# A change to a kernel

A Trainium2 kernel in raw Bass. Each change is traced through the code before it is run; then its result is given, and at the end why.

## The inputs

From the reference program:

~~~python
D_MODEL = 1024
BATCH = 1
SEQ = 256
DEPTH = 2
N_META = 16
A_HEADS = 8
A_HEAD_DIM = 64
KV_LATENT = 128
IDX_HEADS = 8
IDX_DIM = 64
TOPK_MAX = 256
Q_BLOCK = 128
R_HEADS = 4
R_QK_DIM = 64
R_V_DIM = 128
R_CHUNK = 128
ROPE_BASE = 10000.0
N_EXPERTS = 64
N_GROUPS = 8
TOP_GROUPS = 4
TOP_K = 8
D_EXPERT = 256
D_SHARED = 256
ROUTE_SCALE = 2.5
MOE_BLOCK = 128
DN_ALPHA = (2 * DEPTH) ** 0.25
DN_BETA = (8 * DEPTH) ** -0.25
EPS = 1e-6
IN_COLS = (A_HEADS * A_HEAD_DIM, KV_LATENT, IDX_HEADS * IDX_DIM, IDX_DIM, IDX_HEADS,
           R_HEADS * R_QK_DIM, R_HEADS * R_QK_DIM, R_HEADS * R_V_DIM, R_HEADS * R_V_DIM)
D_IN = sum(IN_COLS)
SPLIT_POINTS = tuple(int(v) for v in np.cumsum(IN_COLS)[:-1])
V_COL_START = SPLIT_POINTS[6]
V_COL_END = SPLIT_POINTS[7]
MIX_WIDTH = A_HEADS * A_HEAD_DIM + R_HEADS * R_V_DIM
kernel_name = "hymba_dsa_retnet_deepnorm_moe"
_drawn_inputs = setup_inputs
def setup_inputs(seed: int = 0) -> dict:
    key = jax.random.key(seed)
    ks = jax.random.split(key, 24)
    L = DEPTH
    def nrm(k, shape, scale):
        return jax.random.normal(k, shape, jnp.float32) * scale
    x = nrm(ks[0], (BATCH, SEQ, D_MODEL), 1.0)
    meta_tokens = nrm(ks[1], (N_META, D_MODEL), 1.0)
    w_in = nrm(ks[2], (L, D_MODEL, D_IN), D_MODEL ** -0.5)
    w_in = w_in.at[:, :, V_COL_START:V_COL_END].multiply(DN_BETA)
    w_uk = nrm(ks[3], (L, A_HEADS, A_HEAD_DIM, KV_LATENT), KV_LATENT ** -0.5)
    w_uv = nrm(ks[4], (L, A_HEADS, KV_LATENT, A_HEAD_DIM), KV_LATENT ** -0.5 * DN_BETA)
    kv_norm_w = 1.0 + nrm(ks[5], (L, KV_LATENT), 0.02)
    ret_norm_w = 1.0 + nrm(ks[6], (L, R_HEADS * R_V_DIM), 0.02)
    w_o = nrm(ks[7], (L, MIX_WIDTH, D_MODEL), MIX_WIDTH ** -0.5 * DN_BETA)
    ln1_g = 1.0 + nrm(ks[8], (L, D_MODEL), 0.02)
    ln1_b = nrm(ks[9], (L, D_MODEL), 0.02)
    w_router = nrm(ks[10], (L, D_MODEL, N_EXPERTS), D_MODEL ** -0.5)
    router_bias = nrm(ks[11], (L, N_EXPERTS), 0.01)
    w_gate = nrm(ks[12], (L, N_EXPERTS, D_MODEL, D_EXPERT), D_MODEL ** -0.5)
    w_up = nrm(ks[13], (L, N_EXPERTS, D_MODEL, D_EXPERT), D_MODEL ** -0.5)
    w_down = nrm(ks[14], (L, N_EXPERTS, D_EXPERT, D_MODEL), D_EXPERT ** -0.5 * DN_BETA)
    ws_gate = nrm(ks[15], (L, D_MODEL, D_SHARED), D_MODEL ** -0.5)
    ws_up = nrm(ks[16], (L, D_MODEL, D_SHARED), D_MODEL ** -0.5)
    ws_down = nrm(ks[17], (L, D_SHARED, D_MODEL), D_SHARED ** -0.5 * DN_BETA)
    ln2_g = 1.0 + nrm(ks[18], (L, D_MODEL), 0.02)
    ln2_b = nrm(ks[19], (L, D_MODEL), 0.02)
    return {"x": x, "meta_tokens": meta_tokens, "w_in": w_in, "w_uk": w_uk, "w_uv": w_uv,
            "kv_norm_w": kv_norm_w, "ret_norm_w": ret_norm_w, "w_o": w_o,
            "ln1_g": ln1_g, "ln1_b": ln1_b, "w_router": w_router, "router_bias": router_bias,
            "w_gate": w_gate, "w_up": w_up, "w_down": w_down,
            "ws_gate": ws_gate, "ws_up": ws_up, "ws_down": ws_down,
            "ln2_g": ln2_g, "ln2_b": ln2_b}
def setup_inputs(seed=0):
    import zlib
    import numpy as np
    out = dict(_drawn_inputs(seed))
    spreads = {}
    factors = {'kv_norm_w': 8.0, 'ret_norm_w': 3.068}
    for name, (base, spread) in spreads.items():
        noise = np.random.default_rng([zlib.crc32(name.encode()), seed]).standard_normal(out[name].shape)
        drawn = base * np.exp(spread * noise) if base else spread * noise
        out[name] = __import__('jax').numpy.asarray(drawn.astype(out[name].dtype))
    for name, factor in factors.items():
        out[name] = (out[name] * factor).astype(out[name].dtype)
    return out
~~~

## The kernel

This version passes the check below. Parts that the changes do not touch are left out, as marked.

~~~python
from contextlib import ExitStack
import numpy as np
import concourse.bass as bass
from concourse import mybir
F32 = mybir.dt.float32
I32 = mybir.dt.int32
ALU = mybir.AluOpType
ACT = mybir.ActivationFunctionType
AX = mybir.AxisListType.X
D = 1024
SEQ = 256
DEPTH = 2
META = 16
T = META + SEQ
# ... lines 15 to 17 left out
R_HEADS, R_QK, R_V = 4, 64, 128
E, GROUPS, TOP_GROUPS = 64, 8, 4
F = 256
# ... lines 21 to 23 left out
KC = D // 128
CHUNKS = [(0, 16), (16, 128), (144, 128)]
KEYS = [16, 144, 272]
CAP = 64
EXTRA = 4
ROUNDS = 1 + EXTRA
PAIRS = E // 2
ROW = D + E
# ... lines 32 to 38 left out
QUERIES = [[0, 1, 2], [1, 2]]
FIRST = [0, META]
def tally(rows):
    at, tables = 0, []
# ... lines 43 to 70 left out
NORMS = [(0, 0), (0, 1), (1, 0), (1, 1)]
NORM_ORDER = dict(TURN_ORDER)
NORM_ORDER[(1, 1)] = [1, 2]
NORM = dict(zip(NORMS, tally([NORM_ORDER[i] for i in NORMS])))
NORM_HALF = dict(zip(NORMS[:3], tally([[n for n in NORM_ORDER[i] if n] for i in NORMS[:3]])))
# ... lines 76 to 80 left out
SUM_BANKS = [(4,), (0, 1), (2, 3)]
EXTRA_SUMS = [EXTRA * 5, EXTRA * 9]
SCORED = [3, 5]
SHARED = tally([[1, 2] + ([0] if l == 0 else []) for l in range(DEPTH)])
# ... lines 85 to 95 left out
LATENT = [[(0, [0])] + [(g + 1, list(range(1 + 4 * g, 5 + 4 * g))) for g in range(4)],
# ... lines 97 to 100 left out
N_CONST = sum(n for _, n in CONSTS)
def shape_constants():
    p = np.arange(128)
    c = {"ident": np.eye(128), "ones": np.ones((128, 128)), "alpha": ALPHA * np.eye(128)}
    half = R_QK // 2
# ... lines 106 to 123 left out
def decoder_kernel(nc, a, out):
    ctx = ExitStack()
    with ctx:
        def sb(name, shape, dt=F32):
            return ctx.enter_context(nc.sbuf_tensor(name, shape, dt))
        def sem(name):
            return ctx.enter_context(nc.semaphore(name))
        bank = [ctx.enter_context(nc.psum_tensor(f"bank{i}", [128, 512], F32)) for i in range(8)]
        ring = sb("ring", [128, 6, 4096])
        const = sb("const", [128, N_CONST])
        h_tok = sb("h_tok", [128, 3, D])
        hT = sb("hT", [128, KC, T])
        ln_par = sb("ln_par", [128, 2, D])
# ... lines 137 to 165 left out
        def carve(sizes):
            at, views = 0, {}
# ... lines 168 to 197 left out
        xhat = [region[:, at:at + 3072].rearrange("p (b n) -> p b n", b=3) for at in (9143, 9192)]
        mo = carve([("xg", 2 * ROW), ("xgT", 2 * 1024), ("y", 2 * 1024), ("selg", 2 * T), ("left", T),
# ... lines 200 to 206 left out
        xg = mo["xg"].rearrange("p (b n) -> p b n", b=2)
# ... lines 208 to 220 left out
        k, at = {}, 0
# ... lines 222 to 230 left out
        const_in = sem("const_in")
# ... lines 232 to 238 left out
        ws_down_in = sem("ws_down_in")
        ws_gate_up_in = sem("ws_gate_up_in")
        ln_par_in = sem("ln_par_in")
# ... lines 242 to 295 left out
        xhat_act = sem("xhat_act")
        xhat_dve = sem("xhat_dve")
        h_ready_tok = sem("h_ready_tok")
        hT_turned = sem("hT_turned")
        hT_act = sem("hT_act")
        hT_dve = sem("hT_dve")
# ... lines 302 to 307 stand in the diff
        score_ready = sem("score_ready")
        chosen_ready = sem("chosen_ready")
        gates_ready = sem("gates_ready")
        chosen_turned = sem("chosen_turned")
        left_ready = sem("left_ready")
        list_step = sem("list_step")
# ... lines 314 to 316 left out
        count_ready = sem("count_ready")
        shared_done = sem("shared_done")
        shared_sig = sem("shared_sig")
        hid_ready = sem("hid_ready")
        hid_turned = sem("hid_turned")
        shared_ready = sem("shared_ready")
# ... lines 323 to 328 left out
        scattered = sem("scattered")
# ... lines 330 to 361 left out
        def meta_quads(b, cols, rows=META):
            return [bank[b][32 * q:32 * q + rows, 0:cols] for q in range(4)]
        block = ctx.enter_context(nc.Block())
        @block.sync
        def _(sp):
# ... lines 367 to 369 left out
            def load_key(l):
                for c0, c1, at in KEY_PARTS:
                    src = w_in_v[l:l + 1, :, :, c0:c1].rearrange("l p k n -> (l p) k n")
                    sp.dma_start(in_slot(KEY)[:, :, at:at + c1 - c0], src).then_inc(w_in_in[KEY], 16)
# ... lines 374 to 399 left out
            sp.dma_start(const[:, 0:128], a["consts"][:, 0:128]).then_inc(ident_in, 16)
            sp.dma_start(h_tok[:, 1, :], x_v[:, 0, :]).then_inc(h_in[1], 16)
            load_in(0, V, 0, 4)
            sp.dma_start(h_tok[:, 2, :], x_v[:, 1, :]).then_inc(h_in[2], 16)
            load_in(0, V, 4, KC, v_rest_in)
            sp.dma_start(h_tok[0:META, 0, :], a["meta_tokens"]).then_inc(h_in[0], 16)
# ... lines 406 to 408 left out
            for l in range(DEPTH):
# ... lines 410 to 422 left out
                sp.dma_start(wsd, wsd_v[l:l + 1].rearrange("l p j n -> (l p) j n")).then_inc(ws_down_in, 16)
# ... lines 424 to 431 left out
                if l == 0:
                    sp.dma_start(h_rows[0:META, D:ROW], gates[0:META, 0, :]).then_inc(gates_stored, 16)
# ... lines 434 to 449 left out
                if l + 1 < DEPTH:
                    with sp.Else():
                        def skip_rounds(s):
                            sp.wait_ge(slot_in[s], (l * ROUNDS + 1) * 256)
                            sp.sem_inc(slot_in[s], 256 * EXTRA)
                        load_next_in(l + 1, l * ROUNDS, skip_rounds)
            for n in (1, 2):
                sp.wait_ge(out_ready, n)
                sp.dma_start(out_v[:, n - 1, :], h_tok[:, n, :]).then_inc(out_stored, 16)
            sp.wait_ge(out_stored, 32)
        @block.tensor
        def _(pe):
            ident = k["ident"]
            mm = pe.matmul
            def turn_h(event, n):
                t0, w = CHUNKS[n]
                if event == "start":
                    pe.wait_ge(h_in[n], 16)
                    rows = h_tok[0:w, n, :].rearrange("t (p k) -> t k p", k=KC)
                else:
                    pe.wait_ge(xhat_act, NORM[event][n])
                    if n:
                        pe.wait_ge(xhat_dve, NORM_HALF[event][n])
                    rows = xhat[event[1]][0:w, n, :].rearrange("t (p k) -> t k p", k=KC)
                for half, b in enumerate(TURN_BANKS[event][n]):
                    per = KC if n == 0 else 4
                    for j in range(per):
                        last = pe.transpose(bank[b][:, j * w:(j + 1) * w], rows[:, half * 4 + j, :], ident[0:w, 0:w])
# ... lines 478 to 482 left out
            def turn_lists(g):
                hold_here(pe, list_step, g * (CAP // 4) + CAP // 4)
                own = ident[0:64, 0:64].rearrange("p (q e) -> p e q", e=2)
                for e in range(2):
                    last = mm(bank[7][64 * e:64 * e + 64, 0:PAIRS], mo["list"][0:64, :], own[:, e, :], start=True, stop=True)
                last.then_inc(list_turned, 1)
            def scatter(l, u, n, half, stop=False):
                if n == 0:
                    for q, o in enumerate(meta_quads(SUM_BANKS[0][0], 256)):
                        last = mm(o, selg[:, u, 0:META], y_sb[:, u, q * 256:(q + 1) * 256], start=False, stop=stop,
                                  skip_group_check=True)
                else:
                    t0, w = CHUNKS[n]
# ... lines 496 to 502 stand in the diff
                    rows = xg[:, u, 0:D].rearrange("s (p k) -> s k p", k=KC)
                    for j in range(4):
                        last = pe.transpose(bank[7][:, j * 128:(j + 1) * 128], rows[:, 4 * part + j, :], ident)
                    last.then_inc((xta_done, xtb_done)[part], 1)
# ... lines 507 to 511 left out
                def two_pairs(i, first=False, final=False):
                    for u in range(2):
# ... lines 514 to 533 left out
                            pe.wait_ge(ht_ready, g * 32 + p)
                        if not ends:
                            pe.wait_ge(gathered[1 - u], past * (16 * 16) + ((i + u) * 16 + 16))
                            turn_x(1 - u, 0)
                        if not opens:
# ... lines 539 to 549 stand in the diff
                        for j in range(2):
                            last = pe.transpose(bank[7][:, j * 128:(j + 1) * 128], mo["h"][:, j * 128:(j + 1) * 128], ident)
                        last.then_inc(ht_done, 1)
                        if not opens:
# ... lines 554 to 559 stand in the diff
                        for half in range(2):
                            if not opens or half:
                                pe.wait_ge(y_ready, g * 64 + p * 2 + half)
                            for j in range(2):
                                for e in range(2):
                                    last = mm(bank[6][64 * e:64 * e + 64, :],
                                              mo["h2"][:, j * 128 + 64 * e:j * 128 + 64 * e + 64],
                                              w[:, e, j, half * 512:(half + 1) * 512], start=(j == 0), stop=(j == 1))
# ... lines 568 to 573 stand in the diff
                two_pairs(PAIRS // 2 - 1, final=True)
                pe.reg_add(rounds_run, rounds_run, 1)
            def last_sums(l, r, done, value):
                pe.wait_ge(y_ready, (l * ROUNDS + r) * 64 + 64)
                pe.wait_ge(selg_ready, (l * ROUNDS + r) * 32 + 32)
                for n, half in SUM_ORDER[l]:
                    scatter(l, 1, n, half, stop=True).then_inc(done, 1)
                hold_here(pe, done, value)
                pe.sem_inc(scattered, 1)
# ... lines 583 to 585 left out
            for l in range(DEPTH):
                before = "start" if l == 0 else (l - 1, 1)
                lo = FIRST[l]
# ... lines 589 to 593 left out
                def project_tokens(name, k0=0, k1=KC):
# ... lines 595 to 597 left out
                    for kk in range(k0, k1):
# ... lines 599 to 602 left out
                        else:
                            for q, o in enumerate(meta_quads(b, 128, 32)):
# ... lines 605 to 703 left out
                def out_latent(at, group, members):
                    n, cols = jobs[members[0]][0], 128 * len(members)
                    pe.wait_ge(prob_copied, jb + members[-1] + 1)
                    if at >= 2:
                        pe.wait_ge(olat_ready, LATENT_BASE[l] + at - 1)
# ... lines 709 to 766 left out
                def ret_values(n):
                    t0, w = CHUNKS[n]
                    b = bank[RET_BANK[n]]
                    if n == 0:
                        for h in range(R_HEADS):
                            rows = slice(32 * h, 32 * h + 32)
# ... lines 773 to 820 left out
                for n, half in MIXED[l]:
                    project_out(n, half, range(4, KC)).then_inc(mix_done, 1)
# ... lines 823 to 847 left out
                def turn_hidden(n):
                    t0, w = CHUNKS[n]
                    pe.wait_ge(hid_ready, SHARED[l][n])
# ... lines 851 to 860 left out
                turn_scores(QUERIES[l][:-1], 0)
# ... lines 862 to 869 left out
                pe.wait_ge(const_in, 16)
                pe.wait_ge(chosen_ready, l + 1)
                ch = rows3["chosen"]
                for n in QUERIES[l]:
                    t0, w = CHUNKS[n]
                    pe.transpose(bank[4][0:64, t0:t0 + w], ch[0:w, n, :], ident[0:w, 0:w])
                for n in QUERIES[l]:
                    last = mm(bank[4][:, 448:512], k["ones"][0:CHUNKS[n][1], :], ch[0:CHUNKS[n][1], n, :],
                              start=(n == QUERIES[l][0]), stop=(n == 2))
# ... lines 879 to 882 left out
                def open_sums(n):
                    t0, w = CHUNKS[n]
                    if n == 0:
                        for q, o in enumerate(meta_quads(SUM_BANKS[0][0], 256)):
                            mm(o, k["alpha"][0:w, 0:w], h_tok[0:w, 0, q * 256:(q + 1) * 256], start=True, stop=False,
                               skip_group_check=True)
                    else:
# ... lines 890 to 926 stand in the diff
                        hold_here(pe, ht_ready, (l * ROUNDS + r) * 32)
                        turn_lists(l * ROUNDS + r)
                        round_(l, r)
                        last_sums(l, r, extra_done, EXTRA_SUMS[0] * l + r * len(SUM_ORDER[l]))
                if l + 1 < DEPTH:
                    with pe.Else():
                        for s, per in ((gates_used, 32), (gu_done, 32), (xta_done, 32), (xtb_done, 32), (ht_done, 32),
                                       (y_done, 64), (list_turned, 1)):
                            pe.wait_ge(s, l * (ROUNDS * per) + per)
                            pe.sem_inc(s, EXTRA * per)
                        pe.sem_inc(extra_done, EXTRA_SUMS[l])
                        pe.wait_ge(scattered, l * SCATTERS + 33)
                        pe.sem_inc(scattered, EXTRA * 32)
        @block.scalar
        def _(act):
            def copy(o, i, s):
                act.activation(o, i, ACT.Copy).then_inc(s, 1)
            def rows_to_features(event, n):
# ... lines 945 to 951 left out
                for kk in range(4):
                    last = act.activation(hT[:, kk, t0:t0 + w], b[:, kk * w:(kk + 1) * w], ACT.Identity,
                                          scale=ln_gT[:, ph, l, kk:kk + 1], bias=ln_bT[:, ph, l, kk:kk + 1])
                last.then_inc(hT_act, 1)
            def normalise(l, ph, n):
                act.wait_ge(ln_shift_ready, NORM[(l, ph)][n])
                w = CHUNKS[n][1]
                scale, bias = ln_rstd[0:w, n:n + 1], ln_shift[0:w, n:n + 1]
# ... lines 960 to 967 left out
                last.then_inc(xhat_act, 1)
# ... lines 969 to 982 left out
            def round_(l, r):
                g = l * ROUNDS + r
                def turned(q, u):
                    act.wait_ge(xta_done, g * 32 + q + 1)
                    act.activation(xgT[:, u, 0:4, :], bank[7][:, :].rearrange("p (k s) -> p k s", k=4), ACT.Copy)\
                        .then_inc(xta_ready, 1)
                def two_pairs(i, first=False, final=False):
                    for u in range(2):
                        p = i * 2 + u
                        if not (first and u == 0):
                            act.wait_ge(ha_ready, g * 32 + p)
                        act.wait_ge(gu_done, g * 32 + p + 1)
                        act.activation(mo["sg"], bank[5][:, 0:F], ACT.Sigmoid).then_inc(sig_ready, 1)
                        if not (final and u == 1):
                            turned(p + 1, 1 - u)
                        if not (first and u == 0):
                            act.wait_ge(scattered, l * SCATTERS + r * 32 + p)
                        for half in range(2):
                            act.wait_ge(y_done, g * 64 + p * 2 + half + 1)
                            act.activation(y_sb[:, u, half * 512:(half + 1) * 512], bank[6][:, :], ACT.Copy)\
                                .then_inc(y_ready, 1)
                turned(0, 0)
                two_pairs(0, first=True)
                with act.Fori(1, PAIRS // 2 - 1) as i:
                    two_pairs(i)
                two_pairs(PAIRS // 2 - 1, final=True)
            rows_to_features("start", 1)
            rows_to_features("start", 2)
            for l in range(DEPTH):
# ... lines 1012 to 1037 left out
                if l:
                    act.wait_ge(h_ready_tok, NORM[(l - 1, 1)][0])
# ... lines 1040 to 1063 left out
                def probs(m):
                    n, h = jobs[m]
                    at = next(j for j, (_, members) in enumerate(LATENT[l]) if m in members)
                    group, members = LATENT[l][at]
                    act.wait_ge(prob_turned, jb + m + 1)
                    if at >= 2 and m == members[0]:
                        act.wait_ge(olat_done, LATENT_BASE[l] + at - 1)
# ... lines 1071 to 1074 left out
                    else:
                        act.activation(pT[:, group % 2, 1:n + 1, c:c + 128],
                                       b[:, 128:(n + 1) * 128].rearrange("p (j q) -> p j q", j=n),
                                       ACT.Copy).then_inc(prob_copied, 1)
# ... lines 1079 to 1081 left out
                for m in range(len(jobs) + 3):
# ... lines 1083 to 1087 left out
                    if 1 <= m <= len(jobs):
                        x = job_probs(m - 1)
                        act.wait_ge(inv_ready, jb + m)
                        act.activation(x, x, ACT.Copy, scale=row_inv[:, m - 1:m]).then_inc(prob_ready, 1)
# ... lines 1092 to 1095 left out
                for j, n in enumerate((1, 2, 0)):
# ... lines 1097 to 1116 left out
                    act.wait_ge(ret_turned, RET[l][n])
                    turned = bank[RET_BANK[n]][:, 0:512 if n else 128].rearrange("p (c t) -> p c t", c=4)
                    copy(qkT[:, :, t0:t0 + w], turned[:, :, 0:w], ret_mix)
                def router_rows(t0, t1, part):
                    act.wait_ge(router_sums, l * 2 + part + 1)
# ... lines 1122 to 1128 stand in the diff
                layer_norm(l, 0, lambda: router_rows(lo, 144, 0))
# ... lines 1130 to 1135 stand in the diff
                    w = CHUNKS[n][1]
                    if n:
                        act.activation(hidden[n], bank[7 - n][:, 0:F], ACT.Sigmoid).then_inc(shared_sig, 1)
                    else:
                        for q in range(2):
                            last = act.activation(hidden[0][0:w, q * 128:(q + 1) * 128], bank[7][32 * q:32 * q + w, 256:384], ACT.Sigmoid)
                        last.then_inc(shared_sig, 1)
                def hidden_features(n):
                    t0, w = CHUNKS[n]
                    act.wait_ge(hid_turned, SHARED[l][n])
                    b, c0 = (bank[7 - n], 0) if n else (bank[7], 384)
                    copy(hsT[:, :, t0:t0 + w], b[:, c0:c0 + 2 * w].rearrange("p (j t) -> p j t", j=2), shared_ready)
# ... lines 1148 to 1151 left out
                for n in SHARED[l]:
                    hidden_features(n)
                hold_here(act, count_ready, l + 1)
                most = act.value_load(count_i[0:1, 0:1], min_val=0, max_val=T)
                round_(l, 0)
                with act.If(most > CAP):
                    with act.Fori(1, ROUNDS) as r:
                        round_(l, r)
                if l + 1 < DEPTH:
                    with act.Else():
                        for s, per in ((sig_ready, 32), (xta_ready, 32), (y_ready, 64)):
                            act.wait_ge(s, l * (ROUNDS * per) + per)
# ... lines 1164 to 1166 left out
        def _(dve):
            steps = [0]
            def step(ins):
                steps[0] += 1
                ins.then_inc(dve_step, 1)
            def after_steps():
                dve.wait_ge(dve_step, steps[0])
# ... lines 1174 to 1196 left out
            def part_stats(l, ph, n, half):
                w = CHUNKS[n][1]
                dve.wait_ge(mix_done if ph == 0 else sums_done, (MIXED if ph == 0 else SUMMED)[l][(n, half)])
# ... lines 1200 to 1219 left out
            def close_stats(l, ph, n):
                w = CHUNKS[n][1]
                parts = 4 if n == 0 and ph == 1 else 2
                after_steps()
                step(dve.bn_aggr(ln_mv[0:w, n, :], ln_stats[0:w, n, 0:parts, :].rearrange("p a b -> p (a b)")))
                after_steps()
                dve.tensor_scalar(ln_var[0:w, n:n + 1], ln_mv[0:w, n, 1:2], EPS, None, ALU.add).then_inc(ln_var_ready, 1)
            def stats(l, ph, n):
                for half in range(2 if n else 1):
                    part_stats(l, ph, n, half)
                close_stats(l, ph, n)
            def shift(l, ph, n):
                w = CHUNKS[n][1]
                dve.wait_ge(ln_rstd_ready, NORM[(l, ph)][n])
                dve.tensor_scalar(ln_shift[0:w, n:n + 1], ln_mv[0:w, n, 0:1], ln_rstd[0:w, n:n + 1], -1.0, ALU.mult, ALU.mult)\
                    .then_inc(ln_shift_ready, 1)
            def normalise(l, ph, n):
                src = h_tok[:, n, 512:D] if ph == 0 else bank[SUM_BANKS[n][1]][:, :]
                dve.tensor_scalar(xhat[ph][:, n, 512:D], src, ln_mv[:, n, 0:1], ln_rstd[:, n:n + 1], ALU.subtract, ALU.mult)\
                    .then_inc(xhat_dve, 1)
            def finish(l, ph, n):
                w = CHUNKS[n][1]
                dve.wait_ge(ln_par_in, (2 * l + ph + 1) * 32)
                dve.wait_ge(xhat_act, NORM[(l, ph)][n])
                if n:
                    dve.wait_ge(xhat_dve, NORM_HALF[(l, ph)][n])
                step(dve.tensor_tensor(h_tok[0:w, n, :], xhat[ph][0:w, n, :], ln_par[0:w, 0, :], ALU.mult))
                after_steps()
                dve.tensor_tensor(h_tok[0:w, n, :], h_tok[0:w, n, :], ln_par[0:w, 1, :], ALU.add).then_inc(h_ready_tok, 1)
            def mixer_norm(l):
                if l == 0:
                    stats(l, 0, 0)
                    shift(l, 0, 0)
                stats(l, 0, 1)
                if l == 0:
# ... lines 1255 to 1269 stand in the diff
                shift(l, 1, 1)
                normalise(l, 1, 1)
                part_stats(l, 1, 2, 1)
                close_stats(l, 1, 2)
# ... lines 1274 to 1280 left out
                for n in (1, 2, 0):
                    finish(l, 1, n)
            def last_norm(l):
                def centre(n):
                    dve.wait_ge(ln_par_in, (2 * l + 2) * 32)
                    for half, b in enumerate(SUM_BANKS[n]):
                        cols = slice(half * 512, (half + 1) * 512)
                        step(dve.scalar_tensor_tensor(xhat[1][:, n, cols], bank[b][:, :], ln_mv[:, n, 0:1], ln_par[:, 0, cols],
                                                      ALU.subtract, ALU.mult))
                def scale(n):
                    dve.wait_ge(ln_rstd_ready, NORM[(l, 1)][n])
                    after_steps()
                    dve.scalar_tensor_tensor(h_tok[:, n, :], xhat[1][:, n, :], ln_rstd[:, n:n + 1], ln_par[:, 1, :],
                                             ALU.mult, ALU.add).then_inc(out_ready, 1)
# ... lines 1295 to 1297 left out
                scale(1)
                centre(2)
                scale(2)
            def make_lists(l, g, j0=0, j1=CAP // 8):
                left = mo["left"][0:64, FIRST[l]:T]
                for j in range(j0, j1):
                    eight = mo["list"][0:64, 8 * j:8 * j + 8]
                    dve.max(eight, left).then_inc(list_step, 1)
# ... lines 1306 to 1311 stand in the diff
                dve.tensor_scalar(mo["idf"], bank[7][:, 0:PAIRS], -1.0, None, ALU.mult).then_inc(idf_ready, 1)
                dve.wait_ge(idf_ready, g + 1)
            def round_(l, r, extra, shared_hidden=None):
                g = l * ROUNDS + r
                lo = FIRST[l]
                def turned(q, u):
                    dve.wait_ge(xtb_done, g * 32 + q + 1)
                    dve.tensor_copy(xgT[:, u, 4:8, :], bank[7][:, :].rearrange("p (k s) -> p k s", k=4)).then_inc(xtb_ready, 1)
                def read_gate(q, u):
                    dve.scalar_tensor_tensor(mo["gpair"], xg[:, u, bass.ds(D + q * 2, 2)], 1.0, k["half"], ALU.mult, ALU.mult,
                                             accum_out=mo["gsel"][:, u:u + 1]).then_inc(gate_read, 1)
                if extra:
                    hold_here(dve, gather_over, g)
# ... lines 1325 to 1331 stand in the diff
                    for u in range(2):
                        p = i * 2 + u
                        dve.wait_ge(gate_read, g * 32 + p + 1)
                        dve.wait_ge(scattered, l * SCATTERS + r * 32 + p)
                        dve.tensor_scalar(selg[:, u, lo:T], k["iota_t"][:, lo:T], mo["idf"][:, bass.ds(p, 1)],
                                          mo["gsel"][:, u:u + 1], ALU.is_equal, ALU.mult).then_inc(selg_ready, 1)
                        dve.wait_ge(sig_ready, g * 32 + p + 1)
                        dve.tensor_tensor(mo["ha"], mo["sg"], bank[5][:, 0:F], ALU.mult).then_inc(ha_ready, 1)
                        dve.wait_ge(gu_done, g * 32 + p + 1)
                        dve.wait_ge(ht_done, g * 32 + p)
                        dve.wait_ge(ha_ready, g * 32 + p + 1)
                        dve.tensor_tensor(mo["h"], mo["ha"], bank[5][:, F:2 * F], ALU.mult).then_inc(h_ready, 1)
                        if not (final and u == 1):
                            turned(p + 1, 1 - u)
                            read_gate(p + 1, 1 - u)
                        dve.wait_ge(ht_done, g * 32 + p + 1)
                        dve.tensor_copy(mo["h2"], bank[7][:, 0:F]).then_inc(ht_ready, 1)
                with dve.Fori(0, PAIRS // 2 - 1) as i:
                    two_pairs(i)
                two_pairs(PAIRS // 2 - 1, final=True)
            step(dve.memset(ssq[:], 1.0))
            step(dve.memset(ret_mv[:], 1.0))
            after_steps()
            for n in (1, 2, 0):
                rows_to_features("start", n)
            for l in range(DEPTH):
                lo = FIRST[l]
# ... lines 1359 to 1363 left out
                dve.tensor_scalar(wi[:, 1:3, :], bank[6][:, 72:216].rearrange("p (c n) -> p c n", c=2)[:, :, 64:72],
                                  I_HEADS ** -0.5, None, ALU.mult).then_inc(wi_ready, 1)
# ... lines 1366 to 1369 left out
                dve.tensor_scalar(ckv_var[:, :], ssq[:, :], 1.0 / LAT, EPS, ALU.mult, ALU.add).then_inc(ckv_var_ready, 1)
# ... lines 1371 to 1373 left out
                for n, (t0, w) in enumerate(CHUNKS):
                    dve.scalar_tensor_tensor(ckv[0:w, n, :], bank[7][0:w, n * 128:(n + 1) * 128], ckv_rstd[0:w, n:n + 1],
                                             kvn_w[0:w, :], ALU.mult, ALU.mult).then_inc(ckv_ready, 1)
# ... lines 1377 to 1379 left out
                def choose(n, first):
                    K = KEYS[n]
                    wk = work[:, 0:K]
                    for h in range(I_HEADS):
# ... lines 1384 to 1386 left out
                        dve.scalar_tensor_tensor(wk, rl[:, m % 2, 0:K], wi[:, n, h:h + 1], causal[n] if h == 0 else wk,
                                                 ALU.mult, ALU.add).then_inc(index_added, 1)
# ... lines 1389 to 1398 left out
                dve.wait_ge(const_in, 16)
# ... lines 1400 to 1404 left out
                for m in range(len(jobs) + 4):
# ... lines 1406 to 1420 left out
                    for at, (group, members) in enumerate(LATENT[l]):
                        if members[-1] == m - 4:
                            n = jobs[members[0]][0]
                            dve.wait_ge(olat_done, LATENT_BASE[l] + at + 1)
# ... lines 1425 to 1453 left out
                def ret_gate(n):
# ... lines 1455 to 1461 left out
                    dve.tensor_tensor(o, o, g_, ALU.mult).then_inc(ret_ready, 1)
# ... lines 1463 to 1476 left out
                dve.wait_ge(score_ready, SCORED[l])
# ... lines 1478 to 1501 left out
                step(dve.tensor_tensor(cubes["biased"], cubes["biased"], part["rank"].unsqueeze(3).to_broadcast([128, nq, 8, 8]),
                                       ALU.add))
                after_steps()
                for n in QUERIES[l]:
                    step(dve.max(best8[:, :], s3["biased"][:, n, :]))
                    after_steps()
                    step(dve.match_replace(s3["picked"][:, n, :], best8[:, :], s3["biased"][:, n, :], TAKEN))
                    after_steps()
                dve.tensor_scalar(part["chosen"], part["picked"], -2e38, None, ALU.is_le).then_inc(chosen_ready, 1)
                dve.wait_ge(chosen_ready, l + 1)
                step(dve.tensor_tensor(part["tmp"], part["score"], part["chosen"], ALU.mult))
                after_steps()
                gsum, ginv = mo["gsum"][:, own_chunks], mo["ginv"][:, own_chunks]
                step(dve.tensor_reduce(gsum, part["tmp"], AX, ALU.add))
                after_steps()
                step(dve.reciprocal(ginv, gsum))
                after_steps()
                dve.scalar_tensor_tensor(gates[:, own_chunks, :], part["tmp"], ROUTE_SCALE,
                                         ginv.unsqueeze(2).to_broadcast([128, nq, E]), ALU.mult, ALU.mult)\
                    .then_inc(gates_ready, 1)
                def shared_hidden(n):
                    dve.wait_ge(shared_sig, SHARED[l][n])
                    w = CHUNKS[n][1]
                    if n:
                        parts = [(hidden[n], bank[7 - n][:, 0:F], bank[7 - n][:, F:2 * F])]
                    else:
                        parts = [(hidden[0][0:w, q * 128:(q + 1) * 128], bank[7][32 * q:32 * q + w, 256:384],
                                  bank[7][32 * (q + 2):32 * (q + 2) + w, 256:384]) for q in range(2)]
                    for o, g, _ in parts:
                        step(dve.tensor_tensor(o, o, g, ALU.mult))
                    after_steps()
# ... lines 1533 to 1552 stand in the diff
                    hold_here(dve, extra_done, EXTRA_SUMS[l])
                if l + 1 < DEPTH:
                    with dve.Else():
                        for s, per in ((selg_ready, 32), (gate_read, 32), (ha_ready, 32), (h_ready, 32), (xtb_ready, 32),
                                       (ht_ready, 32), (list_step, CAP // 4), (ids_ready, 1), (idf_ready, 1)):
                            dve.wait_ge(s, l * (ROUNDS * per) + per)
# ... lines 1559 to 1563 left out
        def _(pool):
            steps = [0]
            def step(ins):
                steps[0] += 1
                ins.then_inc(pool_step, 1)
            def after_steps():
                pool.wait_ge(pool_step, steps[0])
# ... lines 1571 to 1573 left out
            after_steps()
# ... lines 1575 to 1582 left out
            def load_ln(l, g_, b_):
                for j, src in enumerate((a[g_], a[b_])):
                    pool.dma_start(ln_par[:, j, :], src[l:l + 1, :].partition_broadcast(128)).then_inc(ln_par_in, 16)
            def layer_norm(l, ph):
                for n in NORM_ORDER[(l, ph)]:
                    w = CHUNKS[n][1]
# ... lines 1589 to 1594 stand in the diff
                for q in range(PAIRS):
                    u = q % 2
                    if q >= 2:
                        hold_here(pool, xtb_done, g * 32 + q - 1)
                        hold_here(pool, gate_read, g * 32 + q - 1)
                    pool.indirect_dma_start(out=xg[:, u, :], out_offset=None, in_=h_rows,
                                            in_offset=bass.IndirectOffsetOnAxis(ap=rank_i[:, q:q + 1], axis=0),
                                            bounds_check=T - 1, oob_is_err=False).then_inc(gathered[u], 16)
                    if q == 3 and between:
                        between()
                pool.wait_ge(gathered[1], pool.snap(rounds_run) * (16 * 16) + 16 * 16)
                pool.sem_inc(gather_over, 1)
                pool.reg_add(rounds_run, rounds_run, 1)
            pool.wait_ge(v_rest_in, 16)
            pool.dma_start(const[:, 128:N_CONST], a["consts"][:, 128:N_CONST]).then_inc(const_in, 16)
            load_mix(0)
            for ph, (g_, b_) in enumerate((("ln1_g", "ln1_b"), ("ln2_g", "ln2_b"))):
# ... lines 1612 to 1617 left out
            for l in range(DEPTH):
# ... lines 1619 to 1621 left out
                pool.wait_ge(const_in, 16)
                for j, n in enumerate((1, 2, 0)):
# ... lines 1624 to 1630 left out
                    for s in range(2):
                        step(pool.tensor_tensor(xa[:, :, s, :], x[:, :, s, :], cs, ALU.mult))
                        step(pool.tensor_tensor(xb[:, :, s, :], x[:, :, 1 - s, :], sn, ALU.mult))
                    after_steps()
                    step(pool.tensor_tensor(x[:, :, 0, :], xa[:, :, 0, :], xb[:, :, 0, :], ALU.subtract))
                    pool.tensor_tensor(x[:, :, 1, :], xa[:, :, 1, :], xb[:, :, 1, :], ALU.add).then_inc(rot_ready, 1)
                    pool.wait_ge(rot_ready, l * 3 + j + 1)
                    after_steps()
                pool.wait_ge(small_mix, l * 64 + 64)
                pool.wait_ge(retn_w0_in, 16)
                for n in RET_ORDER[l]:
                    w, cols, weight = (CHUNKS[n][1], 4 * R_V, retn_w) if n else (128, R_V, retn_w0)
                    pool.wait_ge(gate_sig, RET[l][n])
                    pool.tensor_tensor(gate[0:w, n, 0:cols], gate[0:w, n, 0:cols], sg_tmp[0:w, 0:cols], ALU.mult).then_inc(gate_mul, 1)
                    pool.wait_ge(gate_mul, RET[l][n])
                    pool.tensor_tensor(gate[0:w, n, 0:cols], gate[0:w, n, 0:cols], weight[0:w, :], ALU.mult).then_inc(gate_ready, 1)
                    pool.wait_ge(ret_var_ready, RET[l][n])
# ... lines 1648 to 1661 stand in the diff
                    load_mix(l + 1)
                    load_moe(l + 1)
                round_(l, 0, load_next if l + 1 < DEPTH else None)
                hold_here(pool, count_ready, l + 1)
                most = pool.value_load(count_i[0:1, 0:1], min_val=0, max_val=T)
                with pool.If(most > CAP):
                    with pool.Fori(1, ROUNDS) as r:
                        round_(l, r)
# ... lines 1670 to 1673 left out
                if l + 1 < DEPTH:
                    pool.wait_ge(h_ready_tok, NORM[(l, 1)][0])
# ... lines 1676 to 1695 left out
~~~

## The check

Each version is built for the chip and then run in the instruction-level simulator with its race detector on. The run must end, and the outputs must be finite and agree with the reference within bounds. A version can fail by a data race, a semaphore race, a deadlock, NaN or inf, wrong values, a read of memory that it has not written, or a refusal by the build. The simulator fills memory that was never written with NaN and refuses most reads of bytes that still belong to an earlier tile.

## Change 1, to the kernel above

~~~diff
--- before.py
+++ after.py
@@ -302,6 +302,7 @@
         h_stored = sem("h_stored")
         gates_stored = sem("gates_stored")
         moe_clear = sem("moe_clear")
+        rows_clear = sem("rows_clear")
         router_sums = sem("router_sums")
         router_copied = sem("router_copied")
         router_done = sem("router_done")
@@ -496,7 +497,7 @@
                     last = mm(bank[SUM_BANKS[n][half]][0:w, :], selg[:, u, t0:t0 + w], y_sb[:, u, half * 512:(half + 1) * 512],
                               start=False, stop=stop, skip_group_check=True)
                 return last
-            def round_(l, r):
+            def round_(l, r, shared_piece=None):
                 g = l * ROUNDS + r
                 past = pe.snap(rounds_run)
                 def turn_x(u, part):
@@ -539,11 +540,15 @@
                             pe.wait_ge(y_ready, g * 64 + p * 2)
                             pe.wait_ge(selg_ready, g * 32 + p)
                             scatter(l, 1 - u, 1, 0)
+                        elif shared_piece:
+                            shared_piece(0)
                         if not ends:
                             pe.wait_ge(xta_ready, g * 32 + p + 2)
                             turn_x(1 - u, 1)
                         if not opens:
                             scatter(l, 1 - u, 1, 1)
+                        elif shared_piece:
+                            shared_piece(1)
                         pe.wait_ge(h_ready, g * 32 + p + 1)
                         if not ends:
                             pe.wait_ge(xtb_ready, g * 32 + p + 2)
@@ -554,6 +559,8 @@
                             scatter(l, 1 - u, 2, 0)
                             if l == 0:
                                 scatter(l, 1 - u, 0, 0)
+                        elif shared_piece:
+                            shared_piece(2)
                         pe.wait_ge(ht_ready, g * 32 + p + 1)
                         pe.wait_ge(slot_in[base + 2], arrived)
                         w = ring[:, base + 2, :].rearrange("p (e j n) -> p e j n", e=2, j=2)
@@ -568,6 +575,8 @@
                             last.then_inc(y_done, 1)
                             if half == 0 and not opens:
                                 scatter(l, 1 - u, 2, 1).then_inc(scattered, 1)
+                            elif half == 0 and shared_piece:
+                                shared_piece(3).then_inc(scattered, 1)
                 two_pairs(0, first=True)
                 with pe.Fori(1, PAIRS // 2 - 1) as i:
                     two_pairs(i)
@@ -890,37 +899,41 @@
                         for half, b in enumerate(SUM_BANKS[n]):
                             mm(bank[b][:, :], k["alpha"], h_tok[:, n, half * 512:(half + 1) * 512], start=True, stop=False,
                                skip_group_check=True)
-                def shared_down(n):
+                def shared_down(n, pieces):
                     t0, w = CHUNKS[n]
                     pe.wait_ge(shared_ready, SHARED[l][n])
-                    if n == 0:
-                        parts = [(o, q * 256, 256) for q, o in enumerate(meta_quads(SUM_BANKS[0][0], 256))]
-                    else:
-                        parts = [(bank[b][0:w, :], half * 512, 512) for half, b in enumerate(SUM_BANKS[n])]
-                    for j in range(2):
+                    for at in pieces:
+                        if n == 0:
+                            j, parts = at, [(o, q * 256, 256) for q, o in enumerate(meta_quads(SUM_BANKS[0][0], 256))]
+                        else:
+                            j, half = at // 2, at % 2
+                            parts = [(bank[SUM_BANKS[n][half]][0:w, :], half * 512, 512)]
                         for o, c0, cols in parts:
                             last = mm(o, hsT[:, j, t0:t0 + w], wsd[:, j, c0:c0 + cols], start=False, stop=False,
                                       skip_group_check=True)
                     return last
+                pe.wait_ge(score_ready, SCORED[l])
+                turn_lists(l * ROUNDS)
                 pe.wait_ge(h_ready_tok, NORM[(l, 0)][2])
-                pe.wait_ge(ws_down_in, l * 16 + 16)
+                pe.wait_ge(count_ready, l + 1)
                 open_sums(1)
                 turn_hidden(1)
                 open_sums(2)
                 turn_hidden(2)
-                shared_down(1)
-                pe.wait_ge(score_ready, SCORED[l])
-                turn_lists(l * ROUNDS)
+                pe.wait_ge(ws_down_in, l * 16 + 16)
+                shared_down(1, range(4))
                 if l == 0:
                     turn_hidden(0)
                     open_sums(0)
-                last = shared_down(2)
-                if l == 0:
-                    last = shared_down(0)
-                last.then_inc(scattered, 1)
                 hold_here(pe, count_ready, l + 1)
                 most = pe.value_load(count_i[0:1, 0:1], min_val=0, max_val=T)
-                round_(l, 0)
+                pe.wait_ge(shared_ready, SHARED[l][QUERIES[l][0] if l == 0 else 2])
+                def shared_piece(at):
+                    last = shared_down(2, [at])
+                    if l == 0 and at >= 2:
+                        last = shared_down(0, [at - 2])
+                    return last
+                round_(l, 0, shared_piece)
                 last_sums(l, 0, sums_done, SUMMED[l][SUM_ORDER[l][-1]])
                 with pe.If(most > CAP):
                     with pe.Fori(1, ROUNDS) as r:
@@ -1122,7 +1135,7 @@
                     copy(mo["logitT"][0:E, t0:t1], bank[4][0:E, t0:t1], router_copied)
                 def scores(ns, part):
                     act.wait_ge(router_done, l * 2 + part + 1)
-                    act.wait_ge(moe_clear, l * 2 + 2)
+                    act.wait_ge(moe_clear, l + 1)
                     for n in ns:
                         w = CHUNKS[n][1]
                         act.activation(rows3["score"][0:w, n, :], bank[7][0:w, n * E:(n + 1) * E], ACT.Sigmoid).then_inc(score_ready, 1)
@@ -1130,6 +1143,8 @@
                 scores(QUERIES[l][:-1], 0)
                 router_rows(144, T, 1)
                 scores([2], 1)
+                act.wait_ge(const_in, 16)
+                act.activation(mo["xg"], const[:, 0:2 * ROW], ACT.Copy, scale=0.0).then_inc(rows_clear, 1)
                 def shared_gate(n):
                     act.wait_ge(h_ready_tok, NORM[(l, 0)][1])
                     act.wait_ge(shared_done, SHARED[l][n])
@@ -1255,15 +1270,11 @@
                     rows_to_features((l, 0), 0)
                 shift(l, 0, 1)
                 normalise(l, 0, 1)
-                if l == 0:
-                    finish(l, 0, 0)
                 stats(l, 0, 2)
                 rows_to_features((l, 0), 1)
                 shift(l, 0, 2)
                 normalise(l, 0, 2)
                 rows_to_features((l, 0), 2)
-                finish(l, 0, 1)
-                finish(l, 0, 2)
             def expert_norm(l):
                 stats(l, 1, 1)
                 part_stats(l, 1, 2, 0)
@@ -1306,6 +1317,14 @@
                     hold_here(dve, list_step, g * (CAP // 4) + 2 * j + 1)
                     dve.match_replace(left, eight, left, 0.0).then_inc(list_step, 1)
                     hold_here(dve, list_step, g * (CAP // 4) + 2 * j + 2)
+            def first_lists(l):
+                left, at = mo["left"][0:64, FIRST[l]:T], l * ROUNDS * (CAP // 4)
+                for j in range(CAP // 8):
+                    eight = mo["list"][0:64, 8 * j:8 * j + 8]
+                    dve.max(eight, left).then_inc(list_step, 1)
+                    dve.wait_ge(list_step, at + 2 * j + 1)
+                    dve.match_replace(left, eight, left, 0.0).then_inc(list_step, 1)
+                    dve.wait_ge(list_step, at + 2 * j + 2)
             def read_lists(g):
                 dve.wait_ge(list_turned, g + 1)
                 dve.tensor_scalar(rank_i[:, :], bank[7][:, 0:PAIRS], -1.0, FAR, ALU.mult, ALU.add).then_inc(ids_ready, 1)
@@ -1325,7 +1344,8 @@
                     make_lists(l, g)
                 read_lists(g)
                 if shared_hidden:
-                    shared_hidden(0)
+                    for n in SHARED[l]:
+                        shared_hidden(n)
                 turned(0, 0)
                 read_gate(0, 0)
                 def two_pairs(i, final=False):
@@ -1533,20 +1553,17 @@
                     for o, _, u in parts:
                         last = dve.tensor_tensor(o, o, u, ALU.mult)
                     last.then_inc(hid_ready, 1)
-                shared_hidden(1)
                 dve.wait_ge(chosen_turned, l + 1)
                 dve.scalar_tensor_tensor(mo["left"][0:64, lo:T], bank[4][0:64, lo:T], -1.0, k["iota_t"][0:64, lo:T],
                                          ALU.mult, ALU.mult).then_inc(left_ready, 1)
+                dve.wait_ge(left_ready, l + 1)
+                first_lists(l)
                 step(dve.tensor_reduce(mo["cmax"][0:1, :], bank[4][0:1, 448:512], AX, ALU.max))
                 after_steps()
                 dve.tensor_copy(count_i[0:1, :], mo["cmax"][0:1, :]).then_inc(count_ready, 1)
-                dve.wait_ge(left_ready, l + 1)
-                make_lists(l, l * ROUNDS, 0, 5)
-                shared_hidden(2)
-                make_lists(l, l * ROUNDS, 5)
                 hold_here(dve, count_ready, l + 1)
                 most = dve.value_load(count_i[0:1, 0:1], min_val=0, max_val=T)
-                round_(l, 0, False, shared_hidden if l == 0 else None)
+                round_(l, 0, False, shared_hidden)
                 with dve.If(most > CAP):
                     with dve.Fori(1, ROUNDS) as r:
                         round_(l, r, True)
@@ -1589,6 +1606,15 @@
                     pool.wait_ge(ln_var_ready, NORM[(l, ph)][n])
                     pool.tensor_tensor(ln_rstd[0:w, n:n + 1], ln_var[0:w, n:n + 1], half_pow[0:w, 0:1], ALU.pow)\
                         .then_inc(ln_rstd_ready, 1)
+            def finish(l, n):
+                rows = slice(0, CHUNKS[n][1])
+                pool.wait_ge(ln_par_in, (2 * l + 1) * 32)
+                pool.wait_ge(xhat_act, NORM[(l, 0)][n])
+                if n:
+                    pool.wait_ge(xhat_dve, NORM_HALF[(l, 0)][n])
+                step(pool.tensor_tensor(h_tok[rows, n, :], xhat[0][rows, n, :], ln_par[rows, 0, :], ALU.mult))
+                after_steps()
+                pool.tensor_tensor(h_tok[rows, n, :], h_tok[rows, n, :], ln_par[rows, 1, :], ALU.add).then_inc(h_ready_tok, 1)
             def round_(l, r, between=None):
                 g = l * ROUNDS + r
                 hold_here(pool, ids_ready, g + 1)
@@ -1648,14 +1674,15 @@
                     pool.tensor_tensor(ret_rstd[:, 4 * n:4 * n + 4], ret_var[:, 4 * n:4 * n + 4], half_pow[:, 0:4], ALU.pow)\
                         .then_inc(ret_rstd_ready, 1)
                 layer_norm(l, 0)
+                for n in QUERIES[l]:
+                    finish(l, n)
                 pool.memset(mo["score"], 0.5).then_inc(moe_clear, 1)
-                pool.memset(xg[:, :, :], 0.0).then_inc(moe_clear, 1)
                 for n in QUERIES[l]:
                     t0, w = CHUNKS[n]
                     pool.wait_ge(h_ready_tok, NORM[(l, 0)][n])
                     pool.dma_start(h_rows[t0:t0 + w, 0:D], h_tok[0:w, n, :]).then_inc(h_stored, 16)
                 load_ln(l, "ln2_g", "ln2_b")
-                pool.wait_ge(moe_clear, l * 2 + 2)
+                pool.wait_ge(rows_clear, l + 1)
                 pool.wait_ge(h_stored, (48, 80)[l])
                 pool.wait_ge(gates_stored, (32, 48)[l])
                 def load_next():
~~~

### Trace

1. Hunks in order.
- New semaphore `rows_clear`.
- PE `round_` takes `shared_piece`. On the opening pair it calls pieces 0 to 3, and piece 3 increments `scattered` (banks 2, 3, 4; `hsT`, `wsd`).
- PE `shared_down(n, pieces)` is split up. `turn_lists` moves ahead of `open_sums`, with new waits on `count_ready` and `shared_ready`. The `ws_down_in` wait moves later.
- ACT `scores` waits `moe_clear >= l + 1`.
- ACT zeroes `mo["xg"]` from `const[:, 0:2 * ROW]` and increments `rows_clear`.
- DVE `mixer_norm` loses its three `finish` calls.
- DVE gains `first_lists`. `round_` runs every `shared_hidden(n)` after `read_lists`, and the `count_i` reduce moves after the lists.
- Pool gains `finish` (`h_tok`, `xhat[0]`, `ln_par`, `h_ready_tok`), placed before the score memset. It loses the `xg` memset and waits `rows_clear`.

2. Semaphore counts.
- `moe_clear` now rises once per layer, and ACT waits 1, then 2. This matches.
- `rows_clear` is 1, then 2, and Pool waits `l + 1`.
- `scattered`: one increment from piece 3, 31 from pairs 1 to 31, one from `last_sums`. The total is 33, which agrees with `l * SCATTERS + 33`. Extra rounds pass no `shared_piece` and give 32.
- `h_ready_tok`: Pool's order is `QUERIES[l]`, that is 0, 1, 2 and then 1, 2. This is the order of the removed DVE calls.
- `list_step`: `first_lists` waits `at + 1` up to `at + 16`, with `at` = 0, then 5 × 16 = 80. That equals `g * (CAP // 4)` for g = 0 and 5.

3. Is the new ACT operand in bounds? `2 * ROW` = 2 × 1088 = 2176 columns of `const`, into an `xg` of 2176. `N_CONST` sums `CONSTS`, which is in lines left out, so the bound is not decided here. The bytes read come from the `ident_in` and `const_in` loads. ACT waits `const_in >= 16`, and finite constants times 0.0 give 0.

4. Does the zeroing of `xg` overwrite live data? `mo` and `xhat` appear to be views of one `region`; the carve is left out. `xhat[0]` starts at element 9143 and `xg` is the first carve, 2176 long. ACT reaches the zeroing after waiting `moe_clear`, which Pool increments on a memset issued behind all its `finish` calls. The gathers are held by `pool.wait_ge(rows_clear, l + 1)`. The write is ordered on both sides.

5. Can the new order deadlock? Layer 0:
- Pool runs `finish(0,0)` to `finish(0,2)` on `xhat_act` and `xhat_dve`, neither of which depends on `moe_clear` in the printed lines.
- ACT `scores` follows, then DVE routing, `chosen_turned` and `first_lists` (`list_step` = 16).
- PE `turn_lists` runs, DVE posts `count_ready` and does `read_lists`, then `shared_hidden(1)` waits `shared_sig`.
- PE `open_sums(1)`, then `turn_hidden(1)` waits `hid_ready`, which DVE now supplies.
- The chain continues through 2 and 0 in `SHARED` order, `[1, 2, 0]`.

This closes provided the `shared_done` matmuls, in lines left out, are issued before `turn_lists`.

6. Bank 4: `open_sums(0)` writes it, and DVE reads it for `left` and `cmax`. `pe.wait_ge(count_ready, l + 1)` now precedes `open_sums`, and `count_ready` follows both reads through `left_ready` and `after_steps`. Closed by that wait.

7. Bank 7, first suspicion: does `turn_hidden(0)` or `turn_x(0, 0)` collide with `read_lists`? `turn_hidden(n)` waits `hid_ready`, which DVE posts after `read_lists` has waited `idf_ready`. The first `turn_x` sits behind `pe.wait_ge(shared_ready, ...)` at the last value of the layer: `SHARED[0][0]` = 3, and `SHARED[1][2]` in layer 1. Both are ordered.

8. Bank 7, second suspicion: what orders `turn_lists` against the ACT read of the shared gate of chunk 0? In layer 0 ACT `shared_gate(0)` reads `bank[7][32 * q:32 * q + w, 256:384]` for q = 0, 1, that is quadrants 0 and 1. It waits only `h_ready_tok` and `shared_done`.
- PE `turn_lists` writes `bank[7][0:128, 0:32]`, all four quadrants. It waits `score_ready` and `list_step`.
- `score_ready >= 3` covers the `scores` reads only. `shared_gate` comes later in the ACT stream.
- Before the change, `turn_lists` followed `turn_hidden(2)` and `shared_down(1)`. The wait on `shared_ready` tied PE to ACT's `hidden_features(1)`. The loop `for n in SHARED[l]: hidden_features(n)` follows lines 1148 to 1151, where the gate calls must stand, because `hid_ready` needs `shared_sig`. So PE was behind all gates.
- After the change, `list_step` = 16 comes from DVE `first_lists`. The `shared_hidden(1)` and `shared_hidden(2)` calls, with their waits on `shared_sig`, no longer precede it.
- DVE's chain back to ACT ends at `score_ready`.

No printed line puts the ACT read of bank 7 before the PE write.

9. The same gap appears on the DVE side. `read_lists` reads `bank[7][:, 0:PAIRS]` after `list_turned`, and its first wait on `shared_sig` comes afterwards. ACT's read of columns 256 to 384 and DVE's read of columns 0 to 32 share bank and quadrant with nothing between them. The Trainium skill, page "PSUM — Partial Sum Buffer", states that any two of the three engines on one bank and quadrant collide, with disjoint columns and read against read included, and that guarding goes by bank, not by address. Whether lines 861 to 882 add a PE wait on `shared_sig` is not printed. In layer 1 the gates use banks 6 and 5 only, so the gap is confined to layer 0.

10. Accumulation of the pieces. With `at` = 0 to 3, (j, half) = (0,0), (0,1), (1,0), (1,1) into banks 2, 3, 2, 3, all with `start=False` after `open_sums(2)`. In layer 0, `at` = 2 and 3 add j = 0 and 1 into bank 4. The round's own `start=True` writes go to banks 5, 6 and 7, so the written-bits of banks 0 to 4 stay as they are. All contraction halves are covered.

11. Is `hsT` or `wsd` overwritten while the pieces read it? `wsd` is reloaded in the next layer under waits left out. The printed carve lists `xg`, `xgT`, `y` and `selg` as separate views. ACT's first `y_sb` write and DVE's first `selg` write at p = 0 in layer 0 no longer follow the shared matmuls, since `scattered >= 0` passes at once. That matters only if `hsT` or `wsd` alias those views, and their definitions are left out.

12. Pool `finish`: all operands are SBUF, so they are legal on GpSimd. `after_steps()` orders the two instructions. `load_ln(l, "ln2_g", ...)` overwrites `ln_par` only after the waits on `h_ready_tok`. PE's transposes only read `xhat[0]`.

13. Weighing. The counts, the wait chain and the accumulation close on printed lines. The missing order is structural: in layer 0 the ACT read of bank 7 in `shared_gate(0)` lost its tie to the PE write in `turn_lists` and the DVE reads in `read_lists`. The long DVE routing chain probably separates them in time, and the columns are disjoint, so values may well come out right. A check by semaphore order at bank level should still report the pair. The forecast is a PSUM bank race on bank 7, with a pass as the main alternative.

Verdict before the run: it fails with a data race (chance of passing: 42 in 100).

### Result

The version failed with a data race.

~~~text
PsumBankConflict: PSUM bank conflict (core 0): PE WRITE(bank7) and the earlier Activation READ(bank7) both use PSUM bank 7, partitions 0-31, and nothing orders them: the earlier instruction is Activation instruction #151 and engine PE is only synchronized with Activation instructions through #147.
Prior Instruction I-4238 : ACT Activation wait:S[shared_done]>=3 out=[dt.float32@region_set+10167:[[15232, 16], [1, 128]]] in=[dt.float32@bank7_set+256:[[512, 16], [1, 128]], 0, 1, 0] func=ActivationFunctionType.Sigmoid 
Current Instruction I-1111 :  PE Matmult out=[dt.float32@bank7_set:[[512, 64], [1, 32]]] in=[dt.float32@const_set:[[3154, 64], [2, 32]], dt.float32@region_set+15080:[[15232, 64], [1, 64]]] start_tensor_calc=True stop_tensor_calc=True tile_size=(64, 64) tile_position=(0, 0) 
~~~

## Trying a fix

Step 8 found it, and step 9 the same gap for DVE: I-4238 is the Activation read of bank7 columns 256 to 383 in `shared_gate(0)` (#151, behind `shared_done` >= 3), and I-1111 is the matmul of `turn_lists`. PE needs the third `shared_sig` before it; DVE then inherits that order through `list_turned`.

~~~diff
--- before.py
+++ after.py
@@ -914,4 +914,6 @@
                     return last
                 pe.wait_ge(score_ready, SCORED[l])
+                if l == 0:
+                    pe.wait_ge(shared_sig, SHARED[l][0])
                 turn_lists(l * ROUNDS)
                 pe.wait_ge(h_ready_tok, NORM[(l, 0)][2])
~~~

`SHARED[0][0]` is 3, so all three layer 0 gate reads precede the write. The message calls the read behind `shared_done` >= 3 earlier than `turn_lists`, so its matmuls come before that call in PE's queue and the wait should not deadlock. Layer 1 gates use banks 6 and 5. What remains is a fault this one hid, such as `hsT` or `wsd` sharing bytes with a round buffer while the late pieces read them. A pass is more likely. Chance of passing: 75 in 100.

The patched version passed the check.

The pass confirms that a wait on the third `shared_sig` closes the reported pair without deadlock; the patched version was not run on a chip. It is a cure, and `list_turned` carries the order to the DVE read; no run tested that gap alone. It gives up the overlap of layer 0's `turn_lists` with the gate activations. The rest of the change stays.

## Why change 1 failed

The rule comes from the Trainium skill, page "PSUM — Partial Sum Buffer": two engines on one bank and quadrant must be ordered by a semaphore, whatever the columns. Before the change, the wait in `shared_down(1)` on `shared_ready` supplied that order for `turn_lists`.

On a chip an overlap raises `PSUM_COLLISION` (status 1004) and can give the reader wrong data; whether the two overlap in time is not run.

The trace in hindsight. Step 8 decided it, naming the pair and the lost tie through `shared_ready`. Step 9's doubt is settled: PE was synchronized with Activation only through #147, so no left-out PE wait covers the gate read. Its second gap is closed in the patched version through `list_turned`.

Step 11 is partly false. ACT skips its `scattered` wait at p = 0, and its first `y_sb` write waits `y_done`, which PE posts after pieces 0 to 2, so only piece 3 is unordered against it. DVE's `scattered >= 0` passed at once before the change too. Its first `selg` write follows `xtb_done`, which PE now likely posts ahead of the pieces; the opening `turn_x` calls are left out.

Step 3's bound is settled by the `const` row of 3154, above 2176. The patched version keeps the lines doubted in steps 5 and 11, so the simulator finds no fault there.

Steps 4, 5, 7, 8, 10, 11 and 12 rested partly on left-out lines. Step 13's "probably separates them in time" was a guess, not run.

To carry over. When a PE write to a PSUM bank is moved earlier, list the waits it no longer stands behind, and find for every ACT or DVE access to that bank and quadrant a semaphore chain that still orders it before or after the write. Disjoint columns do not excuse a missing chain.
